# A change to a kernel

A Trainium2 kernel in Tile for eight cores. Each change is traced through the code before it is run; then its result is given, and at the end why.

## The inputs

From the reference program:

~~~python
D_MODEL = 2048
BATCH = 1
SEQ = 256
DEPTH = 1
HEAD_DIM = 128
N_HEADS_MOBA = D_MODEL // (2 * HEAD_DIM)
N_HEADS_FOX = D_MODEL // (2 * HEAD_DIM)
MOBA_WIDTH = N_HEADS_MOBA * HEAD_DIM
FOX_WIDTH = N_HEADS_FOX * HEAD_DIM
MOBA_BLOCK = 256
MOBA_TOPK = 3
MOBA_Q_CHUNK = 64
FOX_Q_BLOCK = 128
D_FF = 4 * D_MODEL
RMS_EPS = 1e-6
IN_WIDTHS = (MOBA_WIDTH, MOBA_WIDTH, MOBA_WIDTH,
             FOX_WIDTH, FOX_WIDTH, FOX_WIDTH,
             N_HEADS_FOX,
             D_MODEL, D_MODEL)
D_IN = sum(IN_WIDTHS)
kernel_name = "moba_fox_gated_hybrid_layer"
_drawn_inputs = setup_float32
def setup_float32(seed: int = 0) -> dict:
    key = jax.random.key(0)
    ks = jax.random.split(key, 11)
    f32 = jnp.float32
    def normal(k, shape, scale):
        return jax.random.normal(k, shape, f32) * scale
    return {
        "x": normal(ks[0], (BATCH, SEQ, D_MODEL), 1.0),
        "norm_mix_g": 1.0 + normal(ks[1], (D_MODEL,), 0.02),
        "w_in": normal(ks[2], (D_MODEL, D_IN), D_MODEL ** -0.5),
        "b_forget": 2.0 + normal(ks[3], (N_HEADS_FOX,), 0.5),
        "w_proj_a": normal(ks[4], (MOBA_WIDTH, D_MODEL), MOBA_WIDTH ** -0.5),
        "w_proj_b": normal(ks[5], (FOX_WIDTH, D_MODEL), FOX_WIDTH ** -0.5),
        "w_out": normal(ks[6], (D_MODEL, D_MODEL), D_MODEL ** -0.5),
        "norm_mlp_g": 1.0 + normal(ks[7], (D_MODEL,), 0.02),
        "w_up": normal(ks[8], (D_MODEL, D_FF), D_MODEL ** -0.5),
        "w_down": normal(ks[9], (D_FF, D_MODEL), D_FF ** -0.5),
        "norm_final_g": 1.0 + normal(ks[10], (D_MODEL,), 0.02),
    }
def setup_float32(seed=0):
    import zlib
    import numpy as np
    out = dict(_drawn_inputs(seed))
    spreads = {}
    factors = {'norm_mix_g': 5.752, 'norm_mlp_g': 3.209, 'norm_final_g': 2.87}
    for name, (base, spread) in spreads.items():
        noise = np.random.default_rng([zlib.crc32(name.encode()), seed]).standard_normal(out[name].shape)
        drawn = base * np.exp(spread * noise) if base else spread * noise
        out[name] = __import__('jax').numpy.asarray(drawn.astype(out[name].dtype))
    for name, factor in factors.items():
        out[name] = (out[name] * factor).astype(out[name].dtype)
    return out
def setup_inputs():
    return {k: jnp.asarray(v).astype(jnp.bfloat16) for k, v in setup_float32(0).items()}
~~~

## The kernel

This version passes the check below.

~~~python
import numpy as np
import ml_dtypes
from concourse import mybir, bass
BF = mybir.dt.bfloat16
F32 = mybir.dt.float32
ALU = mybir.AluOpType
ACT = mybir.ActivationFunctionType
AX = mybir.AxisListType
D = 2048
KT = 16
EPS = 1e-6
SCALE = 128.0 ** -0.5
NEG = -1e30
ALL = ("core_a", "core_b", "hbm")
def input_shard_spec():
    return {
        "w_proj_a": (None, ALL),
        "w_proj_b": (None, ALL),
        "w_out": (None, ALL),
        "norm_mlp_g": (ALL,),
        "w_up": (None, ALL),
        "w_down": (ALL, None),
    }
def _consts():
    bf = ml_dtypes.bfloat16
    p = np.arange(128)
    ident = np.eye(128, dtype=np.float32)
    tri = (p[:, None] <= p[None, :]).astype(np.float32)
    mask = np.where(p[None, :] <= p[:, None], 0.0, NEG).astype(np.float32)
    base = np.zeros((128, 136), np.float32)
    base[p, 7 + (p % 16) * 8] = 1.0
    perm = np.zeros((128, 128), np.float32)
    perm[p, (p % 16) * 8 + p // 16] = 1.0
    grp = (p[:, None] // 8 == p[None, :] // 8).astype(np.float32)
    after = -(p[:, None] > p[None, :]).astype(np.float32)
    early = np.concatenate([ident, tri, after, mask], axis=1).astype(bf)
    late = np.concatenate([base, perm, grp], axis=1).astype(bf)
    par = np.zeros((8, 4), np.float32)
    for c in range(8):
        if c < 4:
            par[c, 0] = 2.0 ** -(2 * c + 1)
            par[c, 1] = 2.0 ** -(2 * c + 2)
        else:
            par[c, 2] = -1.0
            par[c, 3] = -1.0
    return early, late, par
def kernel(tc, ins, outs):
    nc = tc.nc
    x = ins["x"]
    w_in = ins["w_in"]
    out = outs[0]
    early_np, late_np, par_np = _consts()
    early_d = nc.inline_tensor(early_np, name="c_early")
    late_d = nc.inline_tensor(late_np, name="c_late")
    par_d = nc.inline_tensor(par_np, name="c_par")
    pid_sp = nc.sync.partition_id()
    V, S, T = nc.vector, nc.scalar, nc.tensor
    with (
        tc.sbuf_pool(name="w", bufs=1) as wp,
        tc.sbuf_pool(name="act", bufs=1) as ap,
        tc.sbuf_pool(name="tmp", bufs=2) as tp,
        tc.psum_pool(name="ps", bufs=8) as pp,
        tc.manual_schedule(engines={mybir.EngineType.PE, mybir.EngineType.DVE, mybir.EngineType.Activation, mybir.EngineType.SP}),
    ):
        def bank(name):
            return pp.tile([128, 512], F32, name=name, tag="ps")
        queued = []
        held = {}
        def wait_for(inst, name, why):
            tc.add_manual_dep(inst, name, mybir.DependencyInfo(mybir.DependencyClass.Sync, mybir.DependencyReason.DATA), reason=why)
        def mark(name, i):
            for inst in held.get(name, ()):
                wait_for(inst, i.ins.name, "exchange first")
        def load(dst, src, after=None):
            i = nc.sync.dma_start(out=dst, in_=src, allow_slow_non_contiguous=True)
            depth = 7 if len(queued) < 24 else 4
            if len(queued) >= depth:
                wait_for(i.ins, queued[-depth].name, "bounded load queue")
            if after:
                held.setdefault(after, []).append(i.ins)
            queued.append(i.ins)
        early = ap.tile([128, 512], BF, name="early")
        late = ap.tile([128, 392], BF, name="late")
        par = ap.tile([128, 4], F32, name="par")
        bfg = ap.tile([128, 2], BF, name="bfg")
        gst = ap.tile([128, 128], BF, name="gst")
        gst2 = ap.tile([2, 128], BF, name="gst2")
        g3 = ap.tile([128, 256], BF, name="g3")
        x_sb = ap.tile([128, 2, D], BF, name="x_sb")
        x_own = ap.tile([128, 2, 256], BF, name="x_own")
        xT = ap.tile([128, KT, 256], BF, name="xT")
        wq = wp.tile([128, KT, 770], BF, name="wq", tag="wA")
        wg = wp.tile([128, KT, 2, 256], BF, name="wg", tag="wB")
        wpa = wp.tile([128, 8, 256], BF, name="wpa")
        wpb = wp.tile([128, 8, 256], BF, name="wpb")
        wo = wp.tile([128, KT, 256], BF, name="wo")
        wu = wp.tile([128, KT, 1024], BF, name="wu")
        ident = early[:, 0:128]
        tri = early[:, 128:256]
        after = early[:, 256:384]
        mask = early[:, 384:512]
        perm = late[:, 136:264]
        nc.scalar.dma_start(out=early[:, 0:128], in_=early_d[:, 0:128])
        nc.scalar.dma_start(out=gst[0:16, :], in_=ins["norm_mix_g"][:].rearrange("(k p) -> k p", p=128))
        nc.scalar.preload_act_table_set("natural_log_exp_and_others")
        w3 = w_in[:, :].rearrange("(k p) n -> p k n", p=128)
        xv = x[0, :, :].rearrange("(h p) d -> p h d", p=128)
        qoff = pid_sp * 256 + (pid_sp // 4) * 2048
        def load_x(c):
            load(x_sb[:, :, c * 512:(c + 1) * 512], xv[:, :, c * 512:(c + 1) * 512])
        def load_w(c, js):
            ks = slice(4 * c, 4 * c + 4)
            for j in js:
                load(wq[:, ks, j * 256:(j + 1) * 256], w3[:, ks, bass.ds(qoff + j * 1024, 256)])
        load_x(0)
        load_w(0, (0, 1))
        load_x(1)
        load(wq[:, :, 768:770], w3[:, :, bass.ds(6144 + (pid_sp % 4) * 2, 2)])
        load_w(0, (2,))
        load_w(1, (0, 1))
        load_x(2)
        load_w(1, (2,))
        load_x(3)
        load_w(2, (0, 1, 2))
        load(early[:, 128:512], early_d[:, 128:512])
        load(par[:], par_d[bass.ds(pid_sp, 1), :].broadcast_to([128, 4]))
        load(bfg[:], ins["b_forget"][bass.ds((pid_sp % 4) * 2, 2)].unsqueeze(0).broadcast_to([128, 2]))
        load_w(3, (2, 0, 1))
        for j in range(2):
            for c in range(4):
                ks = slice(c * 4, c * 4 + 4)
                load(wg[:, ks, j, :], w3[:, ks, bass.ds(pid_sp * 256 + 6152 + j * 2048, 256)])
        for wt, nm in ((wpa, "w_proj_a"), (wpb, "w_proj_b")):
            for c in range(2):
                ks = slice(c * 4, c * 4 + 4)
                load(wt[:, ks, :], ins[nm][:, :].rearrange("(k p) n -> p k n", p=128)[:, ks, :])
        load(gst2[:], ins["norm_mlp_g"][:].rearrange("(k p) -> k p", p=128))
        load(x_own[:], xv[:, :, bass.ds(pid_sp * 256, 256)])
        for c in range(4):
            ks = slice(c * 4, c * 4 + 4)
            load(wo[:, ks, :], ins["w_out"][:, :].rearrange("(k p) n -> p k n", p=128)[:, ks, :],
                 after={0: "o_src0", 2: "o_src1"}.get(c))
        wu3 = ins["w_up"][:, :].rearrange("(k p) n -> p k n", p=128)
        for c in range(16):
            ks, fs = slice(c % 8 * 2, c % 8 * 2 + 2), slice(c // 8 * 512, c // 8 * 512 + 512)
            load(wu[:, ks, fs], wu3[:, ks, fs], after={1: "m_src0", 7: "x2_src0", 8: "x2_src1"}.get(c))
        load(late[:], late_d[:, :])
        load(g3[:], ins["norm_final_g"][:].rearrange("(j c) -> j c", c=256).unsqueeze(0).broadcast_to([16, 8, 256]))
        wd3 = ins["w_down"][:, :].rearrange("(k p) n -> p k n", p=128)
        wdA = wp.tile([128, 6, D], BF, name="wdA", tag="wA")
        wdB = wp.tile([128, 2, D], BF, name="wdB", tag="wB")
        wd = [wdA[:, f, :] for f in range(6)] + [wdB[:, f, :] for f in range(2)]
        for n in range(4):
            ns = slice(n * 512, n * 512 + 512)
            for c in range(0, 6, 2):
                load(wdA[:, c:c + 2, ns], wd3[:, c:c + 2, ns])
            load(wdB[:, :, ns], wd3[:, 6:8, ns])
        groups = [list(range(8))]
        o_src = [ap.tile([128, 256], BF, name=f"o_src{h}") for h in range(2)]
        o_all = [ap.tile([128, 8, 256], BF, name=f"o_all{h}") for h in range(2)]
        m_src = [ap.tile([128, 256], BF, name=f"m_src{h}") for h in range(2)]
        m_all = ap.tile([128, 8, 256], BF, name="m_all")
        m_half = [ap.tile([128, 8, 128], BF, name=f"m_half{t}") for t in range(2)]
        x2_src = [ap.tile([128, 256], BF, name=f"x2_src{h}") for h in range(2)]
        x2_all = [ap.tile([128, 8, 256], BF, name=f"x2_all{h}") for h in range(2)]
        xr_src = [ap.tile([128, 256], BF, name=f"xr_src{h}") for h in range(2)]
        xr_own = [ap.tile([128, 256], BF, name=f"xr_own{h}") for h in range(2)]
        rs_src = [[ap.tile([128, 512], BF, name=f"rs_src{h}{n}") for n in range(4)] for h in range(2)]
        rs_own = [[ap.tile([128, 512], BF, name=f"rs_own{h}{n}") for n in range(4)] for h in range(2)]
        f_src = [ap.tile([128, 256], BF, name=f"f_src{h}") for h in range(2)]
        f_all = [ap.tile([128, 8, 256], BF, name=f"f_all{h}") for h in range(2)]
        shared = o_all + [m_all] + m_half + x2_all + xr_own + rs_own[0] + rs_own[1] + f_all
        with (
            tc.collective(replica_groups=groups, shared_outs=[t[:] for t in shared], sems=24) as cc,
        ):
            sem_i = [0]
            def gather(dst, src):
                s = cc.sems[sem_i[0]]
                sem_i[0] += 1
                inc = cc.remote_dma_broadcast_einops(dst, src, remote_sem=s, repeat="R p f -> S p R f")
                cc.wait_inc(s, inc, acquire=[dst])
            def a2a(dst, src):
                s = cc.sems[sem_i[0]]
                sem_i[0] += 1
                inc = cc.remote_dma_broadcast_einops(dst, src, remote_sem=s, rearrange="R (S t) f -> S (R t) f")
                cc.wait_inc(s, inc, acquire=[dst])
            warm = ap.tile([128, 256], BF, name="warm")
            V.memset(warm[:], 1.0)
            epsb = ap.tile([128, 1], F32, name="epsb")
            V.memset(epsb[:], EPS)
            onesf = ap.tile([128, 128], F32, name="onesf")
            V.memset(onesf[:], 1.0)
            wps = bank("wps")
            for _ in range(10):
                T.matmul(wps[:, 0:256], lhsT=warm[:, 0:128], rhs=warm[:], start=True, stop=True)
            gT = ap.tile([128, 16], F32, name="gT")
            identf = ap.tile([128, 128], F32, name="identf")
            def gain_cols():
                gps = bank("gps")
                gpsb = gps[:].bitcast(BF)
                T.transpose(gpsb[:, 0:16], gst[0:16, :], early[0:16, 0:16])
                V.tensor_copy(gT[:], gpsb[:, 0:16])
            q_ps, k_ps = bank("q_ps"), bank("k_ps")
            v_ps = [bank("v_ps0"), bank("v_ps1")]
            ss = ap.tile([128, 2, 4], F32, name="ss")
            def x_chunk(c):
                for e in range(2):
                    tps = bank("tps")
                    tpsb = tps[:].bitcast(BF).rearrange("p (k t) -> p k t", t=256)
                    for k in range(2):
                        for h in range(2):
                            kk = c * 4 + e * 2 + k
                            T.transpose(tpsb[:, k, h * 128:(h + 1) * 128], x_sb[:, h, kk * 128:(kk + 1) * 128], ident)
                    if c == 0 and e == 0:
                        gain_cols()
                    for k in range(2):
                        kk = c * 4 + e * 2 + k
                        if e == 0:
                            V.tensor_scalar_mul(xT[:, kk, :], tpsb[:, k, :], gT[:, kk:kk + 1])
                        else:
                            S.activation(xT[:, kk, :], tpsb[:, k, :], ACT.Copy, scale=gT[:, kk:kk + 1])
                for h in range(2):
                    sq = tp.tile([128, 512], BF, name="sq")
                    S.activation(sq[:], x_sb[:, h, c * 512:(c + 1) * 512], ACT.Square, accum_out=ss[:, h, c:c + 1])
            def q_mm(kk, j):
                ps = (q_ps, k_ps)[j]
                for t in range(2):
                    o = j * 256 + t * 128
                    T.matmul(ps[:, t * 256:(t + 1) * 256], lhsT=wq[:, kk, o:o + 128], rhs=xT[:, kk, :],
                             start=kk == 0 and t == 0, stop=kk == KT - 1, skip_group_check=True)
            def v_mm(kk):
                for h in range(2):
                    T.matmul(v_ps[h][:, 0:258], lhsT=xT[:, kk, h * 128:(h + 1) * 128], rhs=wq[:, kk, 512:770],
                             start=kk == 0, stop=kk == KT - 1)
            def q_chunk(c):
                for j in range(2):
                    for kk in range(4 * c, 4 * c + 4):
                        q_mm(kk, j)
            def v_chunk(c):
                for kk in range(4 * c, 4 * c + 4):
                    v_mm(kk)
            x_chunk(0)
            q_chunk(0)
            x_chunk(1)
            V.tensor_copy(identf[:], ident)
            v_chunk(0)
            q_chunk(1)
            x_chunk(2)
            v_chunk(1)
            x_chunk(3)
            q_chunk(2)
            v_chunk(2)
            rstd = ap.tile([128, 2], F32, name="rstd")
            sst = ap.tile([128, 2], F32, name="sst")
            V.tensor_reduce(sst[:], ss[:], axis=AX.X, op=ALU.add)
            S.activation(rstd[:], sst[:], ACT.Ln, scale=1.0 / D, bias=epsb[:])
            S.activation(rstd[:], rstd[:], ACT.Exp, scale=-0.5)
            dg = ap.tile([128, 2, 128], F32, name="dg")
            for h in range(2):
                V.tensor_scalar(dg[:, h, :], identf[:], rstd[:, h:h + 1], SCALE ** 0.5, ALU.mult, ALU.mult)
            v_chunk(3)
            r_ps = bank("r_ps")
            T.matmul(r_ps[:, 0:256], lhsT=onesf[:], rhs=dg[:].rearrange("p a b -> p (a b)"), start=True, stop=True)
            rbc = ap.tile([128, 256], F32, name="rbc")
            V.tensor_copy(rbc[:], r_ps[:, 0:256])
            q_chunk(3)
            tg = [[ap.tile([128, 256], F32, name=f"tg{h}{j}") for j in range(2)] for h in range(2)]
            g_ps = {}
            def gate_steps():
                for j, h in ((0, 0), (1, 0), (0, 1), (1, 1)):
                    ps = bank("g_ps")
                    g_ps[j, h] = ps
                    for t in range(2):
                        for kk in range(KT):
                            T.matmul(ps[:, t * 128:(t + 1) * 128], lhsT=wg[:, kk, j, t * 128:(t + 1) * 128],
                                     rhs=xT[:, kk, h * 128:(h + 1) * 128], start=kk == 0, stop=kk == KT - 1)
                            yield
            steps = gate_steps()
            def fill(n):
                for _ in range(n):
                    next(steps, None)
            def gate_out(j, h):
                V.tensor_tensor(tg[h][j][:].rearrange("p (a b) -> p a b", b=128), g_ps[j, h][:, 0:256].rearrange("p (a b) -> p a b", b=128),
                                rbc[:, h * 128:(h + 1) * 128].unsqueeze(1).broadcast_to([128, 2, 128]), ALU.mult)
                S.activation(tg[h][j][:], tg[h][j][:], ACT.Tanh, scale=0.5 / SCALE ** 0.5)
            z = ap.tile([128, 2, 2], F32, name="z")
            vt = ap.tile([128, 2, 256], BF, name="vt")
            for h in range(2):
                V.scalar_tensor_tensor(z[:, h, :], v_ps[h][:, 256:258], rstd[:, h:h + 1], bfg[:], ALU.mult, ALU.add)
            za = ap.tile([128, 2, 2], F32, name="za")
            S.activation(za[:], z[:], ACT.Abs)
            S.activation(za[:], za[:], ACT.Exp, scale=-1.0)
            S.activation(za[:], za[:], ACT.Ln, bias=1.0)
            qT = ap.tile([128, 2, 2, 128], F32, name="qT")
            kT = ap.tile([128, 2, 2, 128], F32, name="kT")
            q4 = q_ps[:].rearrange("p (t h n) -> p t h n", t=2, h=2)
            k4 = k_ps[:].rearrange("p (t h n) -> p t h n", t=2, h=2)
            def evac(dst, src, h):
                V.tensor_tensor(dst[:, :, h, :], src[:, :, h, :],
                                rbc[:, h * 128:(h + 1) * 128].unsqueeze(1).broadcast_to([128, 2, 128]), ALU.mult)
            evac(qT, q4, 0)
            evac(qT, q4, 1)
            lf = ap.tile([128, 2, 2], F32, name="lf")
            V.scalar_tensor_tensor(lf[:], z[:], 0.0, za[:], ALU.min, ALU.subtract)
            V.tensor_tensor(lf[:], lf[:], par[:, 2:4].unsqueeze(1).broadcast_to([128, 2, 2]), ALU.mult)
            V.tensor_tensor(lf[:], lf[:], par[:, 0:2].unsqueeze(1).broadcast_to([128, 2, 2]), ALU.add)
            lfh = ap.tile([128, 2, 2], BF, name="lfh")
            lfl = ap.tile([128, 2, 2], BF, name="lfl")
            V.tensor_copy(lfh[:], lf[:])
            V.tensor_tensor(lfl[:], lf[:], lfh[:], ALU.subtract)
            for h in range(2):
                S.activation(vt[:, h, :], v_ps[h][:, 0:256], ACT.Copy, scale=rstd[:, h:h + 1])
            evac(kT, k4, 0)
            evac(kT, k4, 1)
            s_ps = [bank("s_ps0"), bank("s_ps1")]
            s3 = [s_ps[0][:, 0:256].rearrange("p (h j) -> p h j", h=2), s_ps[1][:].rearrange("p (h j) -> p h j", h=2)]
            pr = [ap.tile([128, 2, 256], BF, name=f"pr{h}") for h in range(2)]
            pT = [ap.tile([128, 2, 2, 128], BF, name=f"pT{h}") for h in range(2)]
            def bcast(t, h, hd):
                return t[:, h, hd:hd + 1].broadcast_to([128, 128])
            def scores(h):
                n = 128 * (h + 1)
                d = h * 128
                for hd in range(2):
                    T.matmul(s3[h][:, hd, d:d + 128], lhsT=ident, rhs=mask, start=hd == 0, stop=False, skip_group_check=True)
                for hd in range(2):
                    T.matmul(s3[h][:, hd, 0:n], lhsT=qT[:, hd, h, :], rhs=kT[:, hd, 0:h + 1, :].rearrange("p a b -> p (a b)"),
                             start=False, stop=False, skip_group_check=True)
                for hd in range(2):
                    for lx in (lfh, lfl):
                        T.matmul(s3[h][:, hd, 0:128], lhsT=bcast(lx, 0, hd), rhs=after if h else tri, start=False,
                                 stop=h == 0 and lx is lfl, skip_group_check=True)
                        if h == 1:
                            T.matmul(s3[h][:, hd, 128:256], lhsT=bcast(lx, 1, hd), rhs=tri, start=False,
                                     stop=lx is lfl, skip_group_check=True)
            def softmax(h):
                n = 128 * (h + 1)
                mx = tp.tile([128, 2], F32, name="mx")
                V.tensor_reduce(mx[:], s3[h][:, :, 0:n], axis=AX.X, op=ALU.max, negate=True)
                sm = tp.tile([128, 2], F32, name="sm")
                for hd in range(2):
                    S.activation(pr[h][:, hd, 0:n], s3[h][:, hd, 0:n], ACT.Exp, bias=mx[:, hd:hd + 1], accum_out=sm[:, hd:hd + 1])
                return sm
            def normalize(h, sm):
                n = 128 * (h + 1)
                V.reciprocal(sm[:], sm[:])
                for hd in range(2):
                    V.tensor_scalar(pr[h][:, hd, 0:n], pr[h][:, hd, 0:n], sm[:, hd:hd + 1], 0.5, ALU.mult, ALU.mult)
            t_ps = {}
            def transp(h):
                t_ps[h] = bank("t_ps")
                tb = t_ps[h][:].bitcast(BF).rearrange("p (h j q) -> p h j q", h=2, q=128)
                for hd in range(2):
                    for j in range(h + 1):
                        T.transpose(tb[:, hd, j, :], pr[h][:, hd, j * 128:(j + 1) * 128], ident)
                if h == 0:
                    S.activation(pT[h][:, :, 0:1, :], tb[:, :, 0:1, :], ACT.Copy)
                else:
                    V.tensor_copy(pT[h][:], tb[:, :, 0:2, :])
            def pv(h):
                o_ps = bank("o_ps")
                for hd in range(2):
                    for j in range(h + 1):
                        T.matmul(o_ps[:, hd * 128:(hd + 1) * 128], lhsT=vt[:, j, hd * 128:(hd + 1) * 128], rhs=pT[h][:, hd, j, :],
                                 start=j == 0, stop=j == h)
                mark(f"o_src{h}", V.tensor_copy(o_src[h][:], o_ps[:, 0:256]))
                gather(o_all[h][:], o_src[h][:])
            def proj(h):
                p_ps = [[bank(f"p_ps{ab}{t}") for t in range(2)] for ab in range(2)]
                o4 = o_all[h][:].rearrange("p r (a b) -> p (r a) b", b=128)
                tt = [tp.tile([128, 256], F32, name=f"tt{ab}") for ab in range(2)]
                for t in range(2):
                    cs = slice(t * 128, (t + 1) * 128)
                    for ab in range(2):
                        wsb = wpa if ab == 0 else wpb
                        ps = p_ps[ab][t][:, 0:128]
                        for kk in range(8):
                            T.matmul(ps, lhsT=wsb[:, kk, cs], rhs=o4[:, ab * 8 + kk, :], start=kk == 0, stop=kk == 7)
                        V.scalar_tensor_tensor(tt[ab][:, cs], tg[h][ab][:, cs], 1.0, ps, ALU.add, ALU.mult)
                    last = V.tensor_tensor(m_src[h][:, cs], tt[0][:, cs], tt[1][:, cs], ALU.add)
                    if h == 1:
                        gather(m_half[t][:], m_src[h][:, cs])
                mark(f"m_src{h}", last)
                if h == 0:
                    gather(m_all[:], m_src[h][:])
            fill(8)
            scores(0)
            sm0 = softmax(0)
            normalize(0, sm0)
            scores(1)
            transp(0)
            sm1 = softmax(1)
            fill(7)
            pv(0)
            normalize(1, sm1)
            fill(17)
            transp(1)
            gate_out(0, 0)
            fill(8)
            pv(1)
            fill(24)
            gate_out(1, 0)
            proj(0)
            fill(32)
            gate_out(0, 1)
            fill(32)
            gate_out(1, 1)
            nc.scalar.preload_act_table_set("natural_log_exp_and_others")
            proj(1)
            gps2 = bank("gps2")
            gpsb2 = gps2[:].bitcast(BF)
            T.transpose(gpsb2[:, 0:2], gst2[:], early[0:2, 0:2])
            gT2 = ap.tile([128, 2], F32, name="gT2")
            V.tensor_copy(gT2[:], gpsb2[:, 0:2])
            x2r = [ap.tile([128, 2, 128], BF, name=f"x2r{h}") for h in range(2)]
            for h in range(2):
                m4 = m_all[:].rearrange("p r (a b) -> p r a b", b=128)
                w_ps = [bank("w_ps0"), bank("w_ps1")]
                for t in range(2):
                    wps = w_ps[t][:, 0:128]
                    T.matmul(wps, lhsT=x_own[:, h, t * 128:(t + 1) * 128], rhs=ident, start=True, stop=False)
                    for i in range(KT):
                        a, r = i // 8, i % 8
                        T.matmul(wps, lhsT=wo[:, 2 * r + a, t * 128:(t + 1) * 128],
                                 rhs=m4[:, r, a, :] if h == 0 else m_half[a][:, r, :], start=False, stop=i == KT - 1)
                    if t == 0:
                        S.activation(x2_src[h][:, 0:128], wps, ACT.Copy, scale=gT2[:, 0:1])
                    else:
                        mark(f"x2_src{h}", V.tensor_scalar_mul(x2_src[h][:, 128:256], wps, gT2[:, 1:2]))
                gather(x2_all[h][:], x2_src[h][:])
                S.activation(x2r[h][:, 0, :], w_ps[0][:, 0:128], ACT.Copy)
                V.tensor_copy(x2r[h][:, 1, :], w_ps[1][:, 0:128])
            def own_rows(h):
                xt_ps = bank("xt_ps")
                xtb = xt_ps[:].bitcast(BF)
                for t in range(2):
                    T.transpose(xtb[:, t * 128:(t + 1) * 128], x2r[h][:, t, :], ident)
                V.tensor_copy(xr_src[h][:], xtb[:, 0:256])
                a2a(xr_own[h][:], xr_src[h][:])
            own_rows(0)
            u = [ap.tile([128, 8, 128], BF, name=f"u{h}") for h in range(2)]
            for f2, h in ((0, 0), (0, 1), (1, 0), (1, 1)):
                x4 = x2_all[h][:].rearrange("p r (a b) -> p (r a) b", b=128)
                h_ps = bank("h_ps")
                for f in range(4):
                    ff = f2 * 4 + f
                    for kk in range(KT):
                        T.matmul(h_ps[:, f * 128:(f + 1) * 128], lhsT=wu[:, kk, ff * 128:(ff + 1) * 128], rhs=x4[:, kk, :],
                                 start=kk == 0, stop=kk == KT - 1)
                hr = tp.tile([128, 512], BF, name="hr")
                S.activation(hr[:], h_ps[:], ACT.Relu)
                V.tensor_tensor(u[h][:, f2 * 4:f2 * 4 + 4, :].rearrange("p a b -> p (a b)"), hr[:], hr[:], ALU.mult)
                if f2 == 0 and h == 0:
                    own_rows(1)
            grpf = ap.tile([128, 128], F32, name="grpf")
            V.tensor_copy(grpf[:], late[:, 264:392])
            xp = [ap.tile([128, 256], F32, name=f"xp{h}") for h in range(2)]
            r2 = [ap.tile([128, 1], F32, name=f"r2{h}") for h in range(2)]
            y_ps = {}
            def own_stats(h):
                xp_ps = bank("xp_ps")
                T.matmul(xp_ps[:, 0:256], lhsT=perm, rhs=xr_own[h][:], start=True, stop=True)
                S.activation(xp[h][:], xp_ps[:, 0:256], ACT.Copy)
                sq = tp.tile([128, 256], BF, name="sq3")
                sr = tp.tile([128, 1], F32, name="sr")
                S.activation(sq[:], xp[h][:], ACT.Square, accum_out=sr[:])
                return sr
            def own_scale(h, sr):
                rr_ps = bank("rr_ps")
                T.matmul(rr_ps[:, 0:1], lhsT=grpf[:], rhs=sr[:], start=True, stop=True)
                V.tensor_scalar(r2[h][:], rr_ps[:, 0:1], 1.0 / D, EPS, ALU.mult, ALU.add)
                V.reciprocal(r2[h][:], r2[h][:])
            def down(h, n, last=False):
                if last:
                    for i in range(2):
                        d_ps = bank("d_ps")
                        o = n * 512 + i * 256
                        for ff in range(8):
                            T.matmul(d_ps[:, 0:256], lhsT=u[h][:, ff, :], rhs=wd[ff][:, o:o + 256], start=ff == 0, stop=ff == 7)
                        cs = slice(i * 256, i * 256 + 256)
                        if i == 0:
                            S.activation(rs_src[h][n][:, cs], d_ps[:, 0:256], ACT.Copy)
                        else:
                            mark("rs_last", V.tensor_copy(rs_src[h][n][:, cs], d_ps[:, 0:256]))
                        a2a(rs_own[h][n][:, cs], rs_src[h][n][:, cs])
                    return
                d_ps = bank("d_ps")
                for ff in range(8):
                    T.matmul(d_ps[:], lhsT=u[h][:, ff, :], rhs=wd[ff][:, n * 512:(n + 1) * 512], start=ff == 0, stop=ff == 7)
                if n % 2:
                    S.activation(rs_src[h][n][:], d_ps[:], ACT.Copy)
                else:
                    V.tensor_copy(rs_src[h][n][:], d_ps[:])
                a2a(rs_own[h][n][:], rs_src[h][n][:])
            def reduce_rows(h, n):
                if n == 0:
                    y_ps[h] = bank("y_ps")
                for i in range(2):
                    j = n * 2 + i
                    T.matmul(y_ps[h][:, 0:256], lhsT=late[:, 7 - j:135 - j], rhs=rs_own[h][n][:, i * 256:(i + 1) * 256],
                             start=j == 0, stop=j == 7)
            def final_a(h):
                x3 = tp.tile([128, 256], F32, name="x3")
                sq = tp.tile([128, 256], BF, name="sq4")
                s3_ = tp.tile([128, 2], F32, name="s3")
                for i in range(2):
                    cs = slice(i * 128, (i + 1) * 128)
                    V.scalar_tensor_tensor(x3[:, cs], y_ps[h][:, cs], r2[h][:], xp[h][:, cs], ALU.mult, ALU.add)
                    S.activation(sq[:, cs], x3[:, cs], ACT.Square, accum_out=s3_[:, i:i + 1])
                xg = tp.tile([128, 256], F32, name="xg")
                V.tensor_tensor(xg[:], x3[:], g3[:], ALU.mult)
                return xg, s3_
            def final_b(h, xg, s3_):
                z_ps = bank("z_ps")
                T.matmul(z_ps[:, 0:1], lhsT=grpf[:], rhs=s3_[:, 0:1], start=True, stop=False)
                T.matmul(z_ps[:, 0:1], lhsT=grpf[:], rhs=s3_[:, 1:2], start=False, stop=True)
                r3 = tp.tile([128, 1], F32, name="r3")
                S.activation(r3[:], z_ps[:, 0:1], ACT.Ln, scale=1.0 / D, bias=epsb[:])
                S.activation(r3[:], r3[:], ACT.Exp, scale=-0.5)
                V.tensor_scalar_mul(f_src[h][0:64], xg[0:64], r3[0:64])
                S.activation(f_src[h][64:128], xg[64:128], ACT.Copy, scale=r3[64:128])
                ov = out[0, h * 128:(h + 1) * 128, :].rearrange("(r t) (j c) -> (t j) r c", t=16, j=8)
                pieces = 4 if h == 1 else 1
                n = 128 // pieces
                for i in range(pieces):
                    ps = slice(i * n, (i + 1) * n)
                    gather(f_all[h][ps], f_src[h][ps])
                for i in range(pieces):
                    ps = slice(i * n, (i + 1) * n)
                    st = (nc.sync if i % 2 == 0 else nc.scalar).dma_start(out=ov[ps], in_=f_all[h][ps])
                    if h == 0:
                        held["rs_last"] = [st.ins]
            sr0 = own_stats(0)
            down(0, 0)
            own_scale(0, sr0)
            sr1 = own_stats(1)
            down(0, 1)
            own_scale(1, sr1)
            down(0, 2)
            down(0, 3)
            down(1, 0)
            for n in range(4):
                reduce_rows(0, n)
            fa0 = final_a(0)
            down(1, 1)
            final_b(0, *fa0)
            down(1, 2)
            reduce_rows(1, 0)
            down(1, 3, last=True)
            for n in range(1, 4):
                reduce_rows(1, n)
            fa1 = final_a(1)
            final_b(1, *fa1)
~~~

## The check

Each version is built for the chip and then run in the instruction-level simulator with its race detector on. The run must end, and the outputs must be finite and agree with the reference within bounds. A version can fail by a data race, a semaphore race, a deadlock, NaN or inf, wrong values, a read of memory that it has not written, or a refusal by the build. The simulator fills memory that was never written with NaN and refuses most reads of bytes that still belong to an earlier tile. Tile gives a tile its slot at its first write; tiles of one tag take their slots in the order in which the code first writes them, while other ready work may be reordered; a deadlock over slots is found when the kernel is built.

## Change 1, to the kernel above

~~~diff
--- before.py
+++ after.py
@@ -29,12 +29,10 @@
     mask = np.where(p[None, :] <= p[:, None], 0.0, NEG).astype(np.float32)
     base = np.zeros((128, 136), np.float32)
     base[p, 7 + (p % 16) * 8] = 1.0
-    perm = np.zeros((128, 128), np.float32)
-    perm[p, (p % 16) * 8 + p // 16] = 1.0
     grp = (p[:, None] // 8 == p[None, :] // 8).astype(np.float32)
     after = -(p[:, None] > p[None, :]).astype(np.float32)
     early = np.concatenate([ident, tri, after, mask], axis=1).astype(bf)
-    late = np.concatenate([base, perm, grp], axis=1).astype(bf)
+    late = np.concatenate([base, grp], axis=1).astype(bf)
     par = np.zeros((8, 4), np.float32)
     for c in range(8):
         if c < 4:
@@ -80,7 +78,7 @@
                 held.setdefault(after, []).append(i.ins)
             queued.append(i.ins)
         early = ap.tile([128, 512], BF, name="early")
-        late = ap.tile([128, 392], BF, name="late")
+        late = ap.tile([128, 264], BF, name="late")
         par = ap.tile([128, 4], F32, name="par")
         bfg = ap.tile([128, 2], BF, name="bfg")
         gst = ap.tile([128, 128], BF, name="gst")
@@ -99,7 +97,6 @@
         tri = early[:, 128:256]
         after = early[:, 256:384]
         mask = early[:, 384:512]
-        perm = late[:, 136:264]
         nc.scalar.dma_start(out=early[:, 0:128], in_=early_d[:, 0:128])
         nc.scalar.dma_start(out=gst[0:16, :], in_=ins["norm_mix_g"][:].rearrange("(k p) -> k p", p=128))
         nc.scalar.preload_act_table_set("natural_log_exp_and_others")
@@ -143,7 +140,7 @@
         wu3 = ins["w_up"][:, :].rearrange("(k p) n -> p k n", p=128)
         for c in range(16):
             ks, fs = slice(c % 8 * 2, c % 8 * 2 + 2), slice(c // 8 * 512, c // 8 * 512 + 512)
-            load(wu[:, ks, fs], wu3[:, ks, fs], after={1: "m_src0", 7: "x2_src0", 8: "x2_src1"}.get(c))
+            load(wu[:, ks, fs], wu3[:, ks, fs], after={1: "m_src0", 5: "m_src1", 6: "x2_src0", 8: "x2_src1"}.get(c))
         load(late[:], late_d[:, :])
         load(g3[:], ins["norm_final_g"][:].rearrange("(j c) -> j c", c=256).unsqueeze(0).broadcast_to([16, 8, 256]))
         wd3 = ins["w_down"][:, :].rearrange("(k p) n -> p k n", p=128)
@@ -165,13 +162,15 @@
         x2_all = [ap.tile([128, 8, 256], BF, name=f"x2_all{h}") for h in range(2)]
         xr_src = [ap.tile([128, 256], BF, name=f"xr_src{h}") for h in range(2)]
         xr_own = [ap.tile([128, 256], BF, name=f"xr_own{h}") for h in range(2)]
-        rs_src = [[ap.tile([128, 512], BF, name=f"rs_src{h}{n}") for n in range(4)] for h in range(2)]
-        rs_own = [[ap.tile([128, 512], BF, name=f"rs_own{h}{n}") for n in range(4)] for h in range(2)]
+        rs_src0 = ap.tile([128, D], BF, name="rs_src0")
+        rs_own0 = ap.tile([128, 8, 256], BF, name="rs_own0")
+        rs_src = [ap.tile([128, 512], BF, name=f"rs_src{n}") for n in range(4)]
+        rs_own = [ap.tile([128, 512], BF, name=f"rs_own{n}") for n in range(4)]
         f_src = [ap.tile([128, 256], BF, name=f"f_src{h}") for h in range(2)]
         f_all = [ap.tile([128, 8, 256], BF, name=f"f_all{h}") for h in range(2)]
-        shared = o_all + [m_all] + m_half + x2_all + xr_own + rs_own[0] + rs_own[1] + f_all
+        shared = o_all + [m_all] + m_half + x2_all + xr_own + [rs_own0] + rs_own + f_all
         with (
-            tc.collective(replica_groups=groups, shared_outs=[t[:] for t in shared], sems=24) as cc,
+            tc.collective(replica_groups=groups, shared_outs=[t[:] for t in shared], sems=21) as cc,
         ):
             sem_i = [0]
             def gather(dst, src):
@@ -179,22 +178,19 @@
                 sem_i[0] += 1
                 inc = cc.remote_dma_broadcast_einops(dst, src, remote_sem=s, repeat="R p f -> S p R f")
                 cc.wait_inc(s, inc, acquire=[dst])
-            def a2a(dst, src):
+            def a2a(dst, src, pattern="R (S t) f -> S (R t) f"):
                 s = cc.sems[sem_i[0]]
                 sem_i[0] += 1
-                inc = cc.remote_dma_broadcast_einops(dst, src, remote_sem=s, rearrange="R (S t) f -> S (R t) f")
+                inc = cc.remote_dma_broadcast_einops(dst, src, remote_sem=s, rearrange=pattern)
                 cc.wait_inc(s, inc, acquire=[dst])
             warm = ap.tile([128, 256], BF, name="warm")
             V.memset(warm[:], 1.0)
             epsb = ap.tile([128, 1], F32, name="epsb")
             V.memset(epsb[:], EPS)
-            onesf = ap.tile([128, 128], F32, name="onesf")
-            V.memset(onesf[:], 1.0)
             wps = bank("wps")
             for _ in range(10):
                 T.matmul(wps[:, 0:256], lhsT=warm[:, 0:128], rhs=warm[:], start=True, stop=True)
             gT = ap.tile([128, 16], F32, name="gT")
-            identf = ap.tile([128, 128], F32, name="identf")
             def gain_cols():
                 gps = bank("gps")
                 gpsb = gps[:].bitcast(BF)
@@ -242,7 +238,6 @@
             x_chunk(0)
             q_chunk(0)
             x_chunk(1)
-            V.tensor_copy(identf[:], ident)
             v_chunk(0)
             q_chunk(1)
             x_chunk(2)
@@ -255,14 +250,18 @@
             V.tensor_reduce(sst[:], ss[:], axis=AX.X, op=ALU.add)
             S.activation(rstd[:], sst[:], ACT.Ln, scale=1.0 / D, bias=epsb[:])
             S.activation(rstd[:], rstd[:], ACT.Exp, scale=-0.5)
-            dg = ap.tile([128, 2, 128], F32, name="dg")
-            for h in range(2):
-                V.tensor_scalar(dg[:, h, :], identf[:], rstd[:, h:h + 1], SCALE ** 0.5, ALU.mult, ALU.mult)
+            rq = ap.tile([128, 2], F32, name="rq")
+            rqh = ap.tile([128, 2], BF, name="rqh")
+            rql = ap.tile([128, 2], BF, name="rql")
+            V.tensor_scalar_mul(rq[:], rstd[:], SCALE ** 0.5)
+            V.tensor_scalar_mul(rqh[:], rstd[:], SCALE ** 0.5)
+            V.tensor_tensor(rql[:], rq[:], rqh[:], ALU.subtract)
             v_chunk(3)
             r_ps = bank("r_ps")
-            T.matmul(r_ps[:, 0:256], lhsT=onesf[:], rhs=dg[:].rearrange("p a b -> p (a b)"), start=True, stop=True)
-            rbc = ap.tile([128, 256], F32, name="rbc")
-            V.tensor_copy(rbc[:], r_ps[:, 0:256])
+            for h in range(2):
+                for rx in (rqh, rql):
+                    T.matmul(r_ps[:, h * 128:(h + 1) * 128], lhsT=rx[:, h:h + 1].broadcast_to([128, 128]), rhs=ident,
+                             start=rx is rqh, stop=rx is rql)
             q_chunk(3)
             tg = [[ap.tile([128, 256], F32, name=f"tg{h}{j}") for j in range(2)] for h in range(2)]
             g_ps = {}
@@ -287,6 +286,8 @@
             vt = ap.tile([128, 2, 256], BF, name="vt")
             for h in range(2):
                 V.scalar_tensor_tensor(z[:, h, :], v_ps[h][:, 256:258], rstd[:, h:h + 1], bfg[:], ALU.mult, ALU.add)
+            rbc = ap.tile([128, 256], F32, name="rbc")
+            V.tensor_copy(rbc[:], r_ps[:, 0:256])
             za = ap.tile([128, 2, 2], F32, name="za")
             S.activation(za[:], z[:], ACT.Abs)
             S.activation(za[:], za[:], ACT.Exp, scale=-1.0)
@@ -301,12 +302,13 @@
             evac(qT, q4, 0)
             evac(qT, q4, 1)
             lf = ap.tile([128, 2, 2], F32, name="lf")
-            V.scalar_tensor_tensor(lf[:], z[:], 0.0, za[:], ALU.min, ALU.subtract)
-            V.tensor_tensor(lf[:], lf[:], par[:, 2:4].unsqueeze(1).broadcast_to([128, 2, 2]), ALU.mult)
-            V.tensor_tensor(lf[:], lf[:], par[:, 0:2].unsqueeze(1).broadcast_to([128, 2, 2]), ALU.add)
+            lt = ap.tile([128, 2, 2], F32, name="lt")
             lfh = ap.tile([128, 2, 2], BF, name="lfh")
             lfl = ap.tile([128, 2, 2], BF, name="lfl")
-            V.tensor_copy(lfh[:], lf[:])
+            slope = par[:, 0:2].unsqueeze(1).broadcast_to([128, 2, 2])
+            V.scalar_tensor_tensor(lt[:], z[:], 0.0, za[:], ALU.min, ALU.subtract)
+            V.scalar_tensor_tensor(lf[:], lt[:], par[:, 2:3], slope, ALU.mult, ALU.add)
+            V.scalar_tensor_tensor(lfh[:], lt[:], par[:, 2:3], slope, ALU.mult, ALU.add)
             V.tensor_tensor(lfl[:], lf[:], lfh[:], ALU.subtract)
             for h in range(2):
                 S.activation(vt[:, h, :], v_ps[h][:, 0:256], ACT.Copy, scale=rstd[:, h:h + 1])
@@ -383,25 +385,26 @@
                 mark(f"m_src{h}", last)
                 if h == 0:
                     gather(m_all[:], m_src[h][:])
-            fill(8)
+            fill(13)
             scores(0)
             sm0 = softmax(0)
             normalize(0, sm0)
             scores(1)
+            fill(3)
             transp(0)
             sm1 = softmax(1)
-            fill(7)
+            fill(10)
             pv(0)
             normalize(1, sm1)
-            fill(17)
+            fill(20)
             transp(1)
             gate_out(0, 0)
-            fill(8)
+            fill(11)
             pv(1)
-            fill(24)
+            fill(19)
             gate_out(1, 0)
             proj(0)
-            fill(32)
+            fill(20)
             gate_out(0, 1)
             fill(32)
             gate_out(1, 1)
@@ -436,89 +439,99 @@
                 for t in range(2):
                     T.transpose(xtb[:, t * 128:(t + 1) * 128], x2r[h][:, t, :], ident)
                 V.tensor_copy(xr_src[h][:], xtb[:, 0:256])
-                a2a(xr_own[h][:], xr_src[h][:])
+                a2a(xr_own[h][:], xr_src[h][:], "R (S t) f -> S (t R) f")
             own_rows(0)
             u = [ap.tile([128, 8, 128], BF, name=f"u{h}") for h in range(2)]
             for f2, h in ((0, 0), (0, 1), (1, 0), (1, 1)):
                 x4 = x2_all[h][:].rearrange("p r (a b) -> p (r a) b", b=128)
                 h_ps = bank("h_ps")
-                for f in range(4):
+                order = [(f, kk) for f in range(4) for kk in range(KT)]
+                if h == 0:
+                    order.sort(key=lambda i: i[1])
+                for i, (f, kk) in enumerate(order):
                     ff = f2 * 4 + f
-                    for kk in range(KT):
-                        T.matmul(h_ps[:, f * 128:(f + 1) * 128], lhsT=wu[:, kk, ff * 128:(ff + 1) * 128], rhs=x4[:, kk, :],
-                                 start=kk == 0, stop=kk == KT - 1)
+                    T.matmul(h_ps[:, f * 128:(f + 1) * 128], lhsT=wu[:, kk, ff * 128:(ff + 1) * 128], rhs=x4[:, kk, :],
+                             start=i == 0 if h == 0 else kk == 0, stop=kk == KT - 1, skip_group_check=h == 0)
                 hr = tp.tile([128, 512], BF, name="hr")
                 S.activation(hr[:], h_ps[:], ACT.Relu)
                 V.tensor_tensor(u[h][:, f2 * 4:f2 * 4 + 4, :].rearrange("p a b -> p (a b)"), hr[:], hr[:], ALU.mult)
                 if f2 == 0 and h == 0:
                     own_rows(1)
             grpf = ap.tile([128, 128], F32, name="grpf")
-            V.tensor_copy(grpf[:], late[:, 264:392])
-            xp = [ap.tile([128, 256], F32, name=f"xp{h}") for h in range(2)]
-            r2 = [ap.tile([128, 1], F32, name=f"r2{h}") for h in range(2)]
-            y_ps = {}
+            V.tensor_copy(grpf[:], late[:, 136:264])
+            xq = [ap.tile([128, 256], (F32, BF)[h], name=f"xq{h}") for h in range(2)]
+            eq = [ap.tile([128, 1], F32, name=f"eq{h}") for h in range(2)]
+            y_ps = bank("y_ps")
             def own_stats(h):
-                xp_ps = bank("xp_ps")
-                T.matmul(xp_ps[:, 0:256], lhsT=perm, rhs=xr_own[h][:], start=True, stop=True)
-                S.activation(xp[h][:], xp_ps[:, 0:256], ACT.Copy)
                 sq = tp.tile([128, 256], BF, name="sq3")
                 sr = tp.tile([128, 1], F32, name="sr")
-                S.activation(sq[:], xp[h][:], ACT.Square, accum_out=sr[:])
+                S.activation(sq[:], xr_own[h][:], ACT.Square, accum_out=sr[:])
                 return sr
             def own_scale(h, sr):
                 rr_ps = bank("rr_ps")
                 T.matmul(rr_ps[:, 0:1], lhsT=grpf[:], rhs=sr[:], start=True, stop=True)
-                V.tensor_scalar(r2[h][:], rr_ps[:, 0:1], 1.0 / D, EPS, ALU.mult, ALU.add)
-                V.reciprocal(r2[h][:], r2[h][:])
-            def down(h, n, last=False):
-                if last:
-                    for i in range(2):
+                q = tp.tile([128, 1], F32, name="q")
+                V.tensor_scalar(q[:], rr_ps[:, 0:1], 1.0 / D, EPS, ALU.mult, ALU.add)
+                V.tensor_scalar(eq[h][:], q[:], q[:], EPS, ALU.mult, ALU.mult)
+                V.tensor_scalar_mul(xq[h][:], xr_own[h][:], q[:])
+                if h == 1:
+                    T.matmul(y_ps[:, 0:256], lhsT=ident, rhs=xq[1][:], start=True, stop=False)
+            def down(h, n):
+                if h == 1 and n == 3:
+                    for lo, w in ((0, 256), (256, 128), (384, 128)):
                         d_ps = bank("d_ps")
-                        o = n * 512 + i * 256
+                        o = n * 512 + lo
                         for ff in range(8):
-                            T.matmul(d_ps[:, 0:256], lhsT=u[h][:, ff, :], rhs=wd[ff][:, o:o + 256], start=ff == 0, stop=ff == 7)
-                        cs = slice(i * 256, i * 256 + 256)
-                        if i == 0:
-                            S.activation(rs_src[h][n][:, cs], d_ps[:, 0:256], ACT.Copy)
+                            T.matmul(d_ps[:, 0:w], lhsT=u[h][:, ff, :], rhs=wd[ff][:, o:o + w], start=ff == 0, stop=ff == 7)
+                        cs = slice(lo, lo + w)
+                        if lo < 384:
+                            S.activation(rs_src[n][:, cs], d_ps[:, 0:w], ACT.Copy)
                         else:
-                            mark("rs_last", V.tensor_copy(rs_src[h][n][:, cs], d_ps[:, 0:256]))
-                        a2a(rs_own[h][n][:, cs], rs_src[h][n][:, cs])
+                            mark("rs_last", V.tensor_copy(rs_src[n][:, cs], d_ps[:, 0:w]))
+                        if lo != 256:
+                            cs = slice(256 if lo else 0, 512 if lo else 256)
+                            a2a(rs_own[n][:, cs], rs_src[n][:, cs])
                     return
                 d_ps = bank("d_ps")
                 for ff in range(8):
                     T.matmul(d_ps[:], lhsT=u[h][:, ff, :], rhs=wd[ff][:, n * 512:(n + 1) * 512], start=ff == 0, stop=ff == 7)
+                dst = rs_src[n][:] if h else rs_src0[:, n * 512:(n + 1) * 512]
                 if n % 2:
-                    S.activation(rs_src[h][n][:], d_ps[:], ACT.Copy)
+                    S.activation(dst, d_ps[:], ACT.Copy)
                 else:
-                    V.tensor_copy(rs_src[h][n][:], d_ps[:])
-                a2a(rs_own[h][n][:], rs_src[h][n][:])
-            def reduce_rows(h, n):
-                if n == 0:
-                    y_ps[h] = bank("y_ps")
+                    V.tensor_copy(dst, d_ps[:])
+                if h == 1:
+                    a2a(rs_own[n][:], rs_src[n][:])
+                elif n == 3:
+                    a2a(rs_own0[:], rs_src0[:].rearrange("p (j f) -> p j f", j=8), "R (S t) j f -> S (t j) R f")
+            def reduce_rows(n):
                 for i in range(2):
                     j = n * 2 + i
-                    T.matmul(y_ps[h][:, 0:256], lhsT=late[:, 7 - j:135 - j], rhs=rs_own[h][n][:, i * 256:(i + 1) * 256],
-                             start=j == 0, stop=j == 7)
-            def final_a(h):
-                x3 = tp.tile([128, 256], F32, name="x3")
+                    T.matmul(y_ps[:, 0:256], lhsT=late[:, 7 - j:135 - j], rhs=rs_own[n][:, i * 256:(i + 1) * 256],
+                             start=False, stop=j == 7)
+            def sum_rows():
+                a4 = ap.tile([128, 4, 256], BF, name="a4")
+                a2 = ap.tile([128, 2, 256], F32, name="a2")
+                y0 = ap.tile([128, 256], F32, name="y0")
+                V.tensor_tensor(a4[:], rs_own0[:, 0:4, :], rs_own0[:, 4:8, :], ALU.add)
+                V.tensor_tensor(a2[:], a4[:, 0:2, :], a4[:, 2:4, :], ALU.add)
+                V.tensor_tensor(y0[:], a2[:, 0, :], xq[0][:], ALU.add)
+                V.tensor_tensor(y0[:], y0[:], a2[:, 1, :], ALU.add)
+                return y0[:]
+            def final_a(y):
                 sq = tp.tile([128, 256], BF, name="sq4")
-                s3_ = tp.tile([128, 2], F32, name="s3")
-                for i in range(2):
-                    cs = slice(i * 128, (i + 1) * 128)
-                    V.scalar_tensor_tensor(x3[:, cs], y_ps[h][:, cs], r2[h][:], xp[h][:, cs], ALU.mult, ALU.add)
-                    S.activation(sq[:, cs], x3[:, cs], ACT.Square, accum_out=s3_[:, i:i + 1])
-                xg = tp.tile([128, 256], F32, name="xg")
-                V.tensor_tensor(xg[:], x3[:], g3[:], ALU.mult)
-                return xg, s3_
-            def final_b(h, xg, s3_):
+                ss_ = tp.tile([128, 1], F32, name="ss4")
+                S.activation(sq[:], y, ACT.Square, accum_out=ss_[:])
+                xg = tp.tile([128, 256], BF, name="xg")
+                V.tensor_tensor(xg[:], y, g3[:], ALU.mult)
+                return xg, ss_
+            def final_b(h, xg, ss_):
                 z_ps = bank("z_ps")
-                T.matmul(z_ps[:, 0:1], lhsT=grpf[:], rhs=s3_[:, 0:1], start=True, stop=False)
-                T.matmul(z_ps[:, 0:1], lhsT=grpf[:], rhs=s3_[:, 1:2], start=False, stop=True)
+                T.matmul(z_ps[:, 0:1], lhsT=grpf[:], rhs=ss_[:], start=True, stop=True)
                 r3 = tp.tile([128, 1], F32, name="r3")
-                S.activation(r3[:], z_ps[:, 0:1], ACT.Ln, scale=1.0 / D, bias=epsb[:])
+                S.activation(r3[:], z_ps[:, 0:1], ACT.Ln, scale=1.0 / D, bias=eq[h][:])
                 S.activation(r3[:], r3[:], ACT.Exp, scale=-0.5)
-                V.tensor_scalar_mul(f_src[h][0:64], xg[0:64], r3[0:64])
-                S.activation(f_src[h][64:128], xg[64:128], ACT.Copy, scale=r3[64:128])
+                V.tensor_scalar_mul(f_src[h][:], xg[:], r3[:])
                 ov = out[0, h * 128:(h + 1) * 128, :].rearrange("(r t) (j c) -> (t j) r c", t=16, j=8)
                 pieces = 4 if h == 1 else 1
                 n = 128 // pieces
@@ -539,15 +552,12 @@
             down(0, 2)
             down(0, 3)
             down(1, 0)
-            for n in range(4):
-                reduce_rows(0, n)
-            fa0 = final_a(0)
             down(1, 1)
+            fa0 = final_a(sum_rows())
+            down(1, 2)
             final_b(0, *fa0)
-            down(1, 2)
-            reduce_rows(1, 0)
-            down(1, 3, last=True)
+            reduce_rows(0)
+            down(1, 3)
             for n in range(1, 4):
-                reduce_rows(1, n)
-            fa1 = final_a(1)
-            final_b(1, *fa1)
+                reduce_rows(n)
+            final_b(1, *final_a(y_ps[:, 0:256]))
~~~

### Trace

1. Hunks in order.
   - Constants: `perm` goes; `late` shrinks from 392 to 264 columns.
   - `wu` loads: `after=` becomes c=1 `m_src0`, 5 `m_src1`, 6 `x2_src0`, 8 `x2_src1`.
   - Exchange tiles: `rs_src0`, `rs_own0` for half 0, four per-n tiles for half 1; `sems` 24 to 21; `a2a` takes a pattern.
   - `onesf`, `identf`, `dg` go; `rq`, `rqh`, `rql` feed `r_ps`; the `rbc` copy moves down.
   - `lf` chain uses `lt` and two `scalar_tensor_tensor`.
   - `fill` counts change.
   - `own_rows` lands as `(t R)`; `h_ps` for h=0 runs kk-major.
   - Tail: `xq`, `eq`, one `y_ps`, `sum_rows`, new `final_a`/`final_b`, a three-part last `down`.

2. Constants. `base` takes 0:136, `grp` 136:264, and `grpf` copies `late[:, 136:264]`. The largest shifted read is `late[:, 7:135]`, inside `base`. `perm`, `onesf` and `identf` have no remaining reader.

3. Are 21 semaphores enough? `pv` takes 2, `proj(0)` 1, `proj(1)` 2, `x2_all` 2, `own_rows` 2: 9. `down(0,3)` brings 10, `down(1,0..2)` 13, `down(1,3)` 15, `final_b(0)` 16, `final_b(1)` with four pieces 20. The last index is 19, each used once.

4. Can the new held loads block SP for ever? `wu` c=5 waits for `last` of `proj(1)`, which needs `wpa`, `wpb`, `wg` and `o_all1`. All those weight loads precede `wu` in the queue. `x2_src0` needs `wo`, `x_own`, `gst2`, also earlier; `x2_src1` likewise. `wo` c=2 needs only `o_src1`. Nothing required by a mark sits behind its own held load, so the chain advances.

5. `r_ps`. `rqh` is the bf16 rounding of rstd·SCALE^0.5 and `rql` the bf16 remainder. With a step-0 `lhsT` of 128 columns and `rhs=ident`, out[m,n] = rx[n], the same broadcast as before to roughly 16 bits. For h=0 the pair is start then add. For h=1 `start` clears the bank's bits but not data, as the Trainium skill's PSUM page states, and the h=0 sum is finished. `rbc` is copied before `evac(qT, ...)` and before `gate_out`.

6. `lf`. `par[:, 2:3]` equals `par[:, 3:4]` in every row (both 0 or both -1), so one scalar serves both heads. `lt` is min(z,0) minus za; `lf` and `lfh` get the same expression in F32 and BF, and `lfl` their difference. Operands are all SBUF at partition 0.

7. Do the gate groups finish before their reads? Each bank takes 32 steps. Before `gate_out(0, 0)`: 13+3+10+20 = 46, over 32. Before `gate_out(1, 0)`: 46+11+19 = 76, over 64. Then +20 = 96, exactly what `gate_out(0, 1)` needs, then 128. `g_ps[0,1]` is open for 12 steps during `proj(0)`; with four `p_ps` tiles and the preceding gate bank, at most six or so of eight slots are live. No slot cycle appears.

8. `h_ps` for h=0. The sort is stable, so the order is kk=0 with f=0..3, through kk=15 with f=0..3. Only i==0 has `start`. Does f=1 at kk=0 add onto stale data? The first matmul clears the whole bank over all four quadrants, so f=1..3 find clear bits and overwrite, on disjoint columns. This is the skill's PSUM idiom for two groups in one bank. h=1 keeps f-major starts, each group ending before the next one's clear.

9. `own_rows`. Rank R's row S·16+t lands on rank S at partition t·8+R. The removed `perm` moved partition R·16+t to t·8+R, so the layout matches. `grp` groups p//8, one token's eight blocks, so `rr_ps` still sums one token.

10. `down(0, 3)`. Source partition S·16+t, block j, lands at partition t·8+j, slot R: 128 rows of 256 values per sender, 16·8·256 on both sides. `sum_rows` adds slots 0-3 to 4-7, then pairs, then the last two: all eight senders once. All of `rs_src0` is written by n=0..3 before the exchange, and `acquire=[dst]` covers `rs_own0`. Could the partition split (t, j) be mis-addressed? Dim t·8+j merges to one 128-partition run; how the builder lowers it, and the step of eight partitions in step 9, is not printed, so no fault is shown.

11. Arithmetic of the tail. Formerly y = x2 + d/q. Now y' = q·x2 + d = q·y. The norm becomes y'/sqrt(mean(y'²)+q²·EPS), and `eq` is q·q·EPS, passed as the `Ln` bias. The gain and factors agree. BF rounding is added in `xq[1]`, `a4` and `xg`, each near 2^-9 relative, similar to the existing bf16 exchanges.

12. `y_ps`. First write is `T.matmul(y_ps[:, 0:256], lhsT=ident, rhs=xq[1][:], start=True...)`, then eight `reduce_rows` matmuls with `start=False`, stop at j=7. Later tiles after it: five `d_ps`, `z_ps`, three `d_ps`, `z_ps`. If slots rotated strictly, the eighth would need the bank of `y_ps` and hang. Early in the kernel `q_ps` is first written before `k_ps`, two `tps`, two `v_ps` and four more `tps`, nine tiles, while still live; that would hang as well under rotation, whereas slots come from a free pool. No more than a few are live here.

13. PSUM collision in `final_a(y_ps[:, 0:256])`: ScalarE `Square` reads the bank and VectorE multiplies from the same bank, with no data dependence. The skill counts even reads against reads as a collision. Does anything order them? Tile orders any pair of two engines on one bank of a tensor, so the VectorE read follows the ScalarE one. It also takes just one PSUM input, `g3` being in SBUF.

14. The last `down`: lo=0 sends 0:256; lo=256 only copies; lo=384 copies and sends 256:512, after both halves were written. `held["rs_last"]` is set by `final_b(0)`, which now precedes `down(1, 3)`, so `mark` finds the store, and the tensor copy does not depend on that store.

15. Space: removed about 7.4 KB (`onesf`, `identf`, `dg`, `xp`, `x3`, half of `xg`, part of `late`); added about 6.7 KB (`xq`, `a4`, `a2`, `y0`, small ones). No growth.

16. Weighing: no certain fault. The riskiest new access is the pair of `y_ps` reads in `final_a`, closed by Tile's same-bank ordering; next are the new exchange patterns, whose index maps agree. A pass is the forecast, with residual doubt on lowering and rounding.

Verdict before the run: it passes the check (chance of passing: 77 in 100).

### Result

The version deadlocked.

~~~text
concourse.bass_interp.DeadlockException: Deadlock detected!
Tile rs_own0_226 (needed by I-235, InstRemoteDMABroadcastHostgenTriggerAnt from kernel.py::173) is waiting for a slot of tag 'rs_own0' (without tag= or offset=, a tile's tag is its name) of pool 'act' (bufs=1); all of that tag's slots are held by rs_own0_221.
If the tiles on a line above must be live at the same time, raise bufs= for their tag or give some of them another tag.
Core 0, ins I-168, InstDMACopy from kernel.py::73 deadlocked waiting for instruction I-667, InstTensorTensor from kernel.py::382 to complete in instruction I-168
Core 0, ins I-169, InstDMACopy from kernel.py::73 deadlocked waiting for instruction I-168, InstDMACopy from kernel.py::73 to start in instruction I-169
Core 0, ins I-170, InstDMACopy from kernel.py::73 deadlocked waiting for instruction I-169, InstDMACopy from kernel.py::73 to start in instruction I-170
Core 0, ins I-172, InstDMACopy from kernel.py::73 deadlocked waiting for instruction I-773, InstTensorTensor from kernel.py::382 to complete in instruction I-172
Core 0, ins I-173, InstDMACopy from kernel.py::73 deadlocked waiting for instruction I-819, InstTensorScalarPtr from kernel.py::432 to complete in instruction I-173
Core 0, ins I-173, InstDMACopy from kernel.py::73 deadlocked waiting for instruction I-172, InstDMACopy from concourse/k
~~~

## Trying a fix

The first lines name two tiles, rs_own0_221 and rs_own0_226, on one slot of tag rs_own0 in pool act, bufs=1. Without tag= or offset= a tile's name is its tag. The change makes rs_own0 explicitly, then four rs_src tiles, then name=f"rs_own{n}", whose n=0 gives rs_own0 again: 221 plus five is 226. Both stand in shared_outs, so I-235 at kernel.py::173, the tc.collective line, needs both live, and 221 has later uses. name=f"rs_src{n}" repeats rs_src0 in the same way; there down(1, 0) would share a slot with half 0's source. The I-168 to I-173 lines show held loads waiting for compute, likely only stalled behind this; the message is cut. A repair can give the half-1 tiles distinct names. More bufs would instead double the shared slot.

~~~diff
--- before.py
+++ after.py
@@ -165,6 +165,6 @@
         rs_src0 = ap.tile([128, D], BF, name="rs_src0")
         rs_own0 = ap.tile([128, 8, 256], BF, name="rs_own0")
-        rs_src = [ap.tile([128, 512], BF, name=f"rs_src{n}") for n in range(4)]
-        rs_own = [ap.tile([128, 512], BF, name=f"rs_own{n}") for n in range(4)]
+        rs_src = [ap.tile([128, 512], BF, name=f"rs_src1{n}") for n in range(4)]
+        rs_own = [ap.tile([128, 512], BF, name=f"rs_own1{n}") for n in range(4)]
         f_src = [ap.tile([128, 256], BF, name=f"f_src{h}") for h in range(2)]
         f_all = [ap.tile([128, 8, 256], BF, name=f"f_all{h}") for h in range(2)]
~~~

With rs_src10 to rs_src13 and rs_own10 to rs_own13, no exchange tile shares a tag with rs_src0 or rs_own0. Space per partition is two 4 KiB tiles and eight of 1 KiB, 16 KiB, the same as the original's sixteen 1 KiB tiles. No other name repeats in act. What remains is what the deadlock could hide: the lowering of the (t R) and (t j) patterns, the long-lived y_ps bank and bf16 rounding. A pass is likelier than not. Chance of passing: 85 in 100.

The patched version passed the check.

The run confirms that the four new names per family clear the deadlock, and that the exchange patterns, the long-lived `y_ps` bank and the bf16 roundings pass the check; the patched version was not run on a chip. The patch cures the fault for the check and gives up nothing of the change. Renaming the two half-0 tiles instead would serve as well. The `rs_src` rename was not tested alone.

## Why change 1 failed

The rule that decides the case is in the message: without `tag=` or `offset=` a tile's tag is its name, and pool `act`, with `bufs=1`, has one slot per tag. Before the change `name=f"rs_src{h}{n}"` and `name=f"rs_own{h}{n}"` gave two digits each, so all sixteen names differed. Dropping `h` from the half-1 names left one digit, which the new half-0 names also carry.

On a chip. The build stops while the instructions are being ordered, so no program exists and nothing reaches a chip.

The trace in hindsight. Step 1 listed "`rs_src0`, `rs_own0` for half 0, four per-n tiles for half 1" without expanding the f-strings. No step compared tile names. Step 10 traced the bytes of `rs_own0` assuming it owned its buffer. Printing `f"rs_own{n}"` for n=0 beside `name="rs_own0"` would have shown the clash.

Step 12 looked for a slot cycle only in tag `ps`, and step 7 likewise, so "No slot cycle appears" covered PSUM alone. Step 16's "no certain fault" and its forecast of a pass were false for that reason. Step 15 summed space roughly and never asked which tiles share a slot. Its "No growth" stands: the exchange tiles take 16 KiB per partition in the original and in the patched version.

Step 3's count of 20 semaphores stands. Step 4 holds for the dependencies it names: the held loads appear in the message, but the patched version keeps the same `after=` map and passes.

To carry over. When a change adds or renames tiles in a pool, expand every name built with an f-string and check that no more tiles of one name must be live at once than `bufs=` allows (one in a `bufs=1` pool), because the name of a tile without `tag=` or `offset=` is its slot tag.
